# A change to a kernel

A Trainium2 kernel in raw Bass. Each change is traced through the code before it is run; then its result is given, and at the end why.

## The inputs

From the reference program:

~~~python
D_MODEL = 1024
BATCH = 1
SEQ = 512
DEPTH = 1
HGRN_HEADS = 4
HGRN_HEAD_DIM = 128
HGRN_WIDTH = HGRN_HEADS * HGRN_HEAD_DIM
HGRN_CHUNK = 64
FOX_HEADS = 8
FOX_HEAD_DIM = 64
FOX_WIDTH = FOX_HEADS * FOX_HEAD_DIM
FOX_QBLOCK = 128
PEER_HEADS = 8
PEER_DK = 256
PEER_DK_HALF = PEER_DK // 2
N_KEYS = 128
N_EXPERTS = N_KEYS * N_KEYS
PEER_TOPK = 16
PEER_CHUNK = 128
RMS_EPS = 1e-6
_IN_SIZES = (HGRN_WIDTH, HGRN_WIDTH, HGRN_WIDTH, HGRN_WIDTH,
             FOX_WIDTH, FOX_WIDTH, FOX_WIDTH, FOX_HEADS,
             D_MODEL, D_MODEL)
IN_WIDTH = sum(_IN_SIZES)
IN_SPLITS = tuple(int(v) for v in np.cumsum(_IN_SIZES)[:-1])
kernel_name = "hgrn2_fox_gated_peer_block"
_drawn_inputs = setup_inputs
def setup_inputs(seed: int = 0) -> dict:
    key = jax.random.key(seed)
    ks = jax.random.split(key, 16)
    f32 = jnp.float32
    nrm = lambda k, shape, s: jax.random.normal(k, shape, f32) * s
    return {
        "x": nrm(ks[0], (BATCH, SEQ, D_MODEL), 1.0),
        "norm_mix_w": 1.0 + nrm(ks[1], (DEPTH, D_MODEL), 0.02),
        "w_in": nrm(ks[2], (DEPTH, D_MODEL, IN_WIDTH), D_MODEL ** -0.5),
        "hgrn_lb_logits": nrm(ks[3], (DEPTH + 1, HGRN_WIDTH), 0.5),
        "hgrn_norm_w": 1.0 + nrm(ks[4], (DEPTH, HGRN_WIDTH), 0.02),
        "fox_f_bias": 2.0 + nrm(ks[5], (DEPTH, FOX_HEADS), 0.5),
        "w_branch_hgrn": nrm(ks[6], (DEPTH, HGRN_WIDTH, D_MODEL), HGRN_WIDTH ** -0.5),
        "w_branch_fox": nrm(ks[7], (DEPTH, FOX_WIDTH, D_MODEL), FOX_WIDTH ** -0.5),
        "w_out": nrm(ks[8], (DEPTH, D_MODEL, D_MODEL), D_MODEL ** -0.5),
        "norm_ffn_w": 1.0 + nrm(ks[9], (DEPTH, D_MODEL), 0.02),
        "peer_w_q": nrm(ks[10], (DEPTH, D_MODEL, PEER_HEADS * PEER_DK), D_MODEL ** -0.5),
        "peer_sub_keys": nrm(ks[11], (DEPTH, PEER_HEADS, 2, N_KEYS, PEER_DK_HALF), PEER_DK_HALF ** -0.5),
        "peer_u": nrm(ks[12], (DEPTH, N_EXPERTS, D_MODEL), D_MODEL ** -0.5),
        "peer_v": nrm(ks[13], (DEPTH, N_EXPERTS, D_MODEL), 0.5),
        "norm_final_w": 1.0 + nrm(ks[14], (D_MODEL,), 0.02),
    }
def setup_inputs(seed=0):
    import zlib
    import numpy as np
    out = dict(_drawn_inputs(seed))
    spreads = {}
    factors = {'hgrn_norm_w': 3.012, 'norm_final_w': 2.874}
    for name, (base, spread) in spreads.items():
        noise = np.random.default_rng([zlib.crc32(name.encode()), seed]).standard_normal(out[name].shape)
        drawn = base * np.exp(spread * noise) if base else spread * noise
        out[name] = __import__('jax').numpy.asarray(drawn.astype(out[name].dtype))
    for name, factor in factors.items():
        out[name] = (out[name] * factor).astype(out[name].dtype)
    return out
~~~

## The kernel

This version passes the check below. Parts that the changes do not touch are left out, as marked.

~~~python
import concourse.bass as bass
from concourse import mybir
from contextlib import ExitStack
F32 = mybir.dt.float32
F32R = mybir.dt.float32r
BF16 = mybir.dt.bfloat16
U32 = mybir.dt.uint32
ALU = mybir.AluOpType
ACT = mybir.ActivationFunctionType
AX = mybir.AxisListType
P = 128
D = 1024
T = 512
KD = D // P
NT = T // P
HH, HF = 4, 8
DHF = 64
FR = 64 + HF
PH = 8
NK = 128
NC = NK
TOPK = 16
# ... lines 23 to 25 left out
RAW, SPL, RING = 4, 8, 4
# ... lines 27 to 49 left out
HGRN_HALF = 64
# ... lines 51 to 64 left out
QUAD = 4
TS = 3
DT = T - P
S0 = TS * P
TILES = [3, 0, 1, 2]
SLOTS = PH * TOPK
ROWS = 6
NQUAD = DT // QUAD
HOTS = 4
# ... lines 74 to 101 left out
def build(nc, xT, w_in, w_ff, c_head, norm_mix, lb_logits, hgrn_norm, fox_bias, w_a, w_b, w_out, norm_ffn, w_q, keys,
# ... lines 103 to 108 left out
    def sb(ctx, name, shape, dt=F32):
        return ctx.enter_context(nc.sbuf_tensor(name, shape, dt))
    def sem(name):
        return outer.enter_context(nc.semaphore(name))
    with outer:
# ... lines 114 to 116 left out
        ab = sb(outer, "ab", [P, KD, T])
# ... lines 118 to 120 left out
        bank = [outer.enter_context(nc.psum_tensor(f"bank{i}", [P, T], F32)) for i in range(6)]
        x_rows = outer.enter_context(nc.psum_tensor("x_rows", [P, 2, T], F32))
# ... lines 123 to 173 left out
        def split_lo(eng, n):
            eng.wait_ge(hi_done, n + 1)
            eng.tensor_tensor(spl(n, 1, slice(0, W)), raw[:, n % RAW, :],
                              spl(n, 0, slice(0, W)).bitcast(F32), ALU.subtract).then_inc(lo_done, 1)
# ... lines 178 to 189 left out
        ctx = ExitStack()
        with ctx:
# ... lines 192 to 276 left out
            def gpsimd_mixers(pool):
# ... lines 278 to 294 left out
                for n in range(N_IN):
                    split_lo(pool, n + LEAD)
                    if n == FF0 + 1:
# ... lines 298 to 301 left out
                        pool.tensor_tensor(ff[:, 1, :], ff[:, 1, :], negc[:, :], ALU.add).then_inc(ff_abs, 1)
# ... lines 303 to 384 left out
            def scalar_mixers(act_e):
# ... lines 386 to 408 left out
                for n in range(N_IN):
                    if n >= EARLY and unit_of_step(n) is not None:
                        split_hi(act_e, unit_of_step(n))
                    p, part = divmod(n - FX_STEP0, 3)
# ... lines 413 to 417 left out
                    elif n < HI0:
# ... lines 419 to 421 left out
                        act_e.activation(lev[:, n % 2, :], ab[:, n - HQ0, :], ACT.Sigmoid).then_inc(sig_ready, 1)
# ... lines 423 to 452 left out
                    if n - 1 in ON_STEP:
                        h = ON_STEP.index(n - 1)
                        act_e.wait_ge(hg_post, EV * (h + 1))
                        act_e.activation(kk[:, h, :], ab[:, h, :], ACT.Square).then_inc(on_sq, 1)
# ... lines 457 to 460 left out
            def vector_mixers(dve):
# ... lines 462 to 474 left out
                for k in range(1, KD):
# ... lines 476 to 478 left out
                    dve.tensor_tensor(kc[:, 0, :], bank[6 + k % 2][:, :], kc[:, 0, :], ALU.add).then_inc(sum_ready, 1)
# ... lines 480 to 482 left out
                dve.tensor_tensor(lbt[:, 3, :], lbt[:, 1, :], lbt[:, 4, :], ALU.subtract).then_inc(lb_diff, 1)
# ... lines 484 to 495 left out
                def pre1(e):
# ... lines 497 to 506 left out
                    dve.tensor_tensor(o[:, :, 0, :], mid, c[:, :, 0, :], ALU.subtract).then_inc(hg_diff, 1)
# ... lines 508 to 563 left out
                def fox_out(p):
                    dve.wait_ge(fx_pv, p + 1)
                    dve.tensor_copy(ab[:, 4 + p, :], bank[7][:, :]).then_inc(fx_out, 1)
                for n in range(N_IN):
                    pr = pbank(n)
                    if n - 3 in ON_STEP:
                        h = ON_STEP.index(n - 3)
                        dve.wait_ge(on_mm, h + 1)
                        dve.tensor_scalar(cum[:, h, :], mean_bank(h), 1.0 / P, EPS,
                                          ALU.mult, ALU.add).then_inc(on_mean, 1)
# ... lines 574 to 581 left out
                    if n == N_IN - 1:
                        for k in range(KD):
                            dve.wait_ge(ab_hi, k + 1)
                            dve.tensor_tensor(abs_[:, 1, k, :], ab[:, k, :], abs_[:, 0, k, :].bitcast(F32),
                                              ALU.subtract).then_inc(ab_lo, 1)
# ... lines 587 to 612 left out
                    if HF0 < n <= HQ0:
                        f = n - 1
                        dve.wait_ge(f_sig, f + 1)
                        dve.tensor_scalar(cum[:, f, :], kk[:, f, :], lbt[:, 5, f:f + 1], lbt[:, 4, f:f + 1],
                                          ALU.mult, ALU.add).then_inc(f_ready, 1)
# ... lines 618 to 638 left out
                    if n == FF0 + 5:
                        dve.wait_ge(ff_log, 1)
                        dve.tensor_tensor_scan(negc[:, :], ff[:, 1, :], ff[:, 0, :], 0.0,
                                               ALU.mult, ALU.subtract).then_inc(ff_scan, 1)
# ... lines 643 to 647 left out
                    p, part = divmod(n - FX_STEP0, 3)
# ... lines 649 to 667 left out
            def tensor_mixers(pe):
                def project(n):
# ... lines 670 to 673 left out
                    if HI0 <= n < FF0:
                        i, s0 = n % 4, (n & ~3) % SPL
                        t = slice(i * P, (i + 1) * P)
                        half = spl_a if s0 < RING else spl_b
# ... lines 678 to 684 left out
                def half_blocks(b, k, q):
                    for i in range(T // HGRN_HALF):
                        c = slice(i * HGRN_HALF, (i + 1) * HGRN_HALF)
                        rows = slice(i % 2 * HGRN_HALF, (i % 2 + 1) * HGRN_HALF)
# ... lines 689 to 726 left out
                def fox_scores_mm(p):
# ... lines 728 to 742 left out
                    for i in (3, 2, 0, 1):
                        for a in range(2):
                            rows = slice(DHF * a, DHF * (a + 1))
# ... lines 746 to 773 left out
                for n in range(N_IN):
# ... lines 775 to 787 left out
                    p, part = divmod(n - FX_STEP0, 3)
# ... lines 789 to 801 left out
        ctx = ExitStack()
        with ctx:
            abs_ = sb(ctx, "ab_split", [P, 2, KD, T], F32R)
            gate = sb(ctx, "gate", [P, 2, 2, T])
            part = sb(ctx, "part", [P, 2, T])
# ... lines 807 to 862 left out
            def scalar_queries(act_e):
                for k in range(KD):
# ... lines 865 to 868 left out
                    act_e.activation(abs_[:, 0, k, :], ab[:, k, :], ACT.Copy).then_inc(ab_hi, 1)
# ... lines 870 to 898 left out
            def vector_queries(dve):
                for c in range(KD):
# ... lines 901 to 910 left out
                    dve.tensor_tensor(act[:, 1, c, :], mbuf[:, c % 2, :], act[:, 0, c, :].bitcast(F32),
                                      ALU.subtract).then_inc(m_lo, 1)
                for c in range(KD):
# ... lines 914 to 929 left out
                    dve.tensor_tensor(abs_[:, 1, c, :], mbuf[:, c % 2, :], abs_[:, 0, c, :].bitcast(F32),
                                      ALU.subtract).then_inc(hw_lo, 1)
                dve.wait_ge(h_ms, 1)
                dve.tensor_scalar(nb[:, 0, :], bank[6][:, :], 1.0 / D, EPS, ALU.mult, ALU.add).then_inc(h_mean, 1)
# ... lines 934 to 943 left out
                for j in range(NQ):
# ... lines 945 to 949 left out
                    if j < KD:
# ... lines 951 to 957 left out
                        dve.tensor_tensor(act[:, 1, j, :], mbuf[:, j % 2, :], act[:, 0, j, :].bitcast(F32),
                                          ALU.subtract).then_inc(x2_lo, 1)
# ... lines 960 to 962 left out
            def tensor_queries(pe):
# ... lines 964 to 996 left out
                def token_rows(k):
                    pe.wait_ge(x2_ready, k + 1)
                    nc.tensor.transpose(x_rows[:, k // 4, k % 4 * P:(k % 4 + 1) * P],
                                        mbuf[:, k % 2, S0:S0 + P], ident).then_inc(x2_tr, 1)
# ... lines 1001 to 1040 left out
        rows = sb(outer, "rows", [P, ROWS, D])
        aws = sb(outer, "aws", [P, 2, AWS, DT], F32R)
        expert = sb(outer, "expert", [P, SLOTS], U32)
        z_row = sb(outer, "z_row", [P, SLOTS])
        g_row = sb(outer, "g_row", [P, SLOTS])
        a_row = sb(outer, "a_row", [P, SLOTS])
# ... lines 1047 to 1050 left out
        row_in = [sem(f"row_in{i}") for i in range(ROWS)]
        row_used = sem("row_used")
        z_gelu, a_ready = sem("z_gelu"), sem("a_ready")
        def mix_gates(sp, part_no):
            half, c = part_no % 2, expert_chunk(4 * part_no)
            sp.dma_start(gates_in[:, half, :, :, :].rearrange("p b c t -> p b (c t)"),
                         dense_d[:, :, c * TB:(c + 4) * TB].rearrange("b p x -> p b x")) \
                .then_inc(mix_in[half], 16)
        def mix_gelu(sp, part_no):
            half, c = part_no % 2, expert_chunk(4 * part_no)
            for s in range(4):
                sp.wait_ge(gelu_stored[s], 16 * (c // 4 + 1))
            sp.dma_start(gelu_in[:, half, :, :], gelu_d[c:c + 4, :, :].rearrange("c p t -> p c t")) \
                .then_inc(mix_in[half], 16)
        def gather(pool, g):
            if g < SLOTS:
                pool.wait_ge(expert_ready, g // (2 * TOPK) + 1)
            if g >= ROWS:
                pool.wait_ge(row_used, g - ROWS + 1)
            s = g % SLOTS
            pool.indirect_dma_start(out=rows[:, g % ROWS, :], out_offset=None,
                                    in_=u_rows[:, :] if g < SLOTS else v_rows,
                                    in_offset=bass.IndirectOffsetOnAxis(ap=expert[:, s:s + 1], axis=0)) \
                .then_inc(row_in[g % ROWS], 16)
        def u_dot(dve, g, x):
            row = rows[:, g % ROWS, :]
            dve.wait_ge(row_in[g % ROWS], 16 * (g // ROWS + 1))
            dve.scalar_tensor_tensor(out=row, in0=row, scalar=1.0, in1=x, op0=ALU.mult, op1=ALU.mult,
                                     accum_out=z_row[:, g:g + 1]).then_inc(row_used, 1)
        ctx = ExitStack()
        with ctx:
            gl = sb(ctx, "gl", [P, 4, DT])
            lists = sb(ctx, "lists", [P, 8 * NK])
            knock = lists[:, 0:4 * NK]
            cand = lists[:, 4 * NK:8 * NK].rearrange("p (h a b) -> p h a b", h=2, a=TOPK)
            pick = lists[:, :].rearrange("p (l a b) -> p l a b", l=4, a=TOPK)
# ... lines 1087 to 1091 left out
            slot = sb(ctx, "slot", [P, 2, 3, PH, TOPK])
            expert_f = sb(ctx, "expert_f", [P, 2, TOPK])
            slot_t = sb(ctx, "slot_t", [P, 3, DT])
# ... lines 1095 to 1105 stand in the diff
            heads_read = sem("heads_read")
            z_free = sem("z_free")
            tk_shift, tk_exp, tk_slots, tk_tr = sem("tk_shift"), sem("tk_exp"), sem("tk_slots"), sem("tk_tr")
            tchain = sem("tchain")
            hot_ready, hotg_ready = sem("hot_ready"), sem("hotg_ready")
# ... lines 1111 to 1114 left out
                return bank[3][:, at:at + 4 * TOPK]
            iota = bank[3][:, 0:P]
            rank = small(P).bitcast(U32).rearrange("p (a s k) -> p a s k", a=2, s=2)
# ... lines 1118 to 1150 stand in the diff
            @block.sync
            def _(sp):
                def scores(m):
                    if m >= PAIRS:
                        sp.wait_ge(heads_read, m - PAIRS + 1)
# ... lines 1156 to 1164 left out
                for j in range(2 * NC):
# ... lines 1166 to 1168 left out
                    if j == GATES_MIX_AT[0]:
                        for half in range(2):
                            sp.wait_ge(stage_stored[half], 16 * (DT // TB // 2))
                    for part_no in range(2):
                        if GATES_MIX_AT[part_no] == j:
# ... lines 1174 to 1176 left out
                    if j == FINAL_W_AT:
                        sp.wait_ge(tk_slots, NT)
                        sp.dma_start(lists[:, :], norm_final).then_inc(final_in, 16)
                    part_no = (j - NC) // 4 + 2
                    if j >= NC and j % 4 == 2 and part_no < NC // 4:
                        sp.wait_ge(a_mult, 4 * (part_no - 2) + 4)
# ... lines 1183 to 1189 stand in the diff
                            sp.wait_ge(f_wide, i + 1)
                        else:
                            sp.wait_ge(f_out, i + 2)
                        sp.dma_start(y[i * P:(i + 1) * P, half * T:(half + 1) * T],
                                     rows[:, i, half * T:(half + 1) * T]).then_inc(stored, 16)
                sp.wait_ge(stored, 16 * (2 * TS + 1))
            @block.gpsimd
            def _(pool):
                for j in range(NC):
# ... lines 1199 to 1202 left out
                for g in range(len(GATHER_AT), 2 * SLOTS):
                    gather(pool, g)
            @block.scalar
            def _(act_e):
                def weight_hi(j):
                    act_e.wait_ge(a_mult, j + 1)
                    if j >= AWS:
                        act_e.wait_ge(unit_used, V0 + j - AWS + 1)
                    act_e.activation(aws[:, 0, j % AWS, :], aw[:, j % 2, :], ACT.Copy).then_inc(a_hi, 1)
                act_e.wait_ge(iota_in, 16)
                act_e.activation(iota, iota_f[:, :], ACT.Copy).then_inc(iota_ready, 1)
                for j in range(NC):
# ... lines 1215 to 1217 left out
                    kept = j >= NC - KEPT
                    if j == NC - KEPT:
                        for half in range(2):
                            act_e.wait_ge(stage_stored[half], 16 * (DT // TB // 2))
# ... lines 1222 to 1224 left out
                    act_e.activation(z, bank[j % 2][:, 0:DT], ACT.Gelu).then_inc(z_free, 1)
                    for q in range(NQUAD):
                        if QUAD_AT[q] != j:
                            continue
                        b, at = divmod(q * QUAD, TB)
# ... lines 1230 to 1232 left out
                        act_e.activation(stage[:, b % 2, :, at:at + QUAD],
                                         bank[4 + q % 2][:, :].rearrange("p (t c) -> p c t", t=QUAD),
                                         ACT.Copy).then_inc(quad_out, 1)
                        if at == TB - QUAD:
                            act_e.wait_ge(quad_out, q + 1)
                            act_e.dma_start(dense_d[b, :, :], stage[:, b % 2, :, :].rearrange("p c t -> p (c t)")) \
                                .then_inc(stage_stored[b % 2], 16)
                    for q in range(NQUAD):
                        if QUAD_AT[q] == j + 1:
# ... lines 1242 to 1248 stand in the diff
                        act_e.wait_ge(z_free, j + 1)
                        act_e.dma_start(gelu_d[j, :, :], gl[:, j % 4, :]).then_inc(gelu_stored[j % 4], 16)
                    for i in range(NT):
                        if EXP_AT[i] == j:
                            act_e.wait_ge(tk_shift, i + 1)
                            act_e.activation(slot[:, i % 2, 2, :, :], slot[:, i % 2, 2, :, :], ACT.Exp) \
                                .then_inc(tk_exp, 1)
                    if j == NC - 3:
                        act_e.wait_ge(row_used, SLOTS)
                        act_e.activation(a_row[:, :], z_row[:, :], ACT.Gelu).then_inc(z_gelu, 1)
                        weight_hi(0)
                        weight_hi(1)
                for j in range(NC):
                    if j + 2 < NC:
                        weight_hi(j + 2)
                    if V0 + LEAD + j < N_UNITS:
# ... lines 1265 to 1271 stand in the diff
                            .then_inc(f_root, 1)
# ... lines 1273 to 1279 stand in the diff
                    act_e.activation(fin[:, i, ROOT:ROOT + 1], fin[:, i, SUM_SQ1:SUM_SQ1 + 1], ACT.Sqrt,
                                     bias=fin[:, i, BIAS:BIAS + 1], scale=1.0 / D).then_inc(f_root, 1)
                    act_e.wait_ge(f_inv, i + 2)
                    act_e.activation(rows[:, i, 0:T], rows[:, ROWS - 1, 0:T] if i % 2 else rows[:, ROWS - 2, 0:T],
                                     ACT.Copy, scale=fin[:, i, INV:INV + 1]).then_inc(f_wide, 1)
            @block.vector
            def _(dve):
                count = [0]
                made = [0, 0]
                def mark(ins):
                    count[0] += 1
                    ins.then_inc(tchain, 1)
                def settle(hold=False):
                    dve.wait_ge(tchain, count[0])
                    if hold:
                        dve.nop(nofuse=True)
                def dots(n):
                    for g in range(made[0], made[0] + n):
                        u_dot(dve, g, x_rows[:, :, :].rearrange("p b t -> p (b t)"))
                    made[0] += n
                def quads(n):
                    for q in range(made[1], made[1] + n):
# ... lines 1302 to 1311 stand in the diff
                        return n * (x + 1) // PIECES - n * x // PIECES
                    if m % 4 == 0 and m and x == 2:
                        normalise(m // 4 - 1)
                    quads(share(PAIR_QUADS[m]))
                    dots(share(PAIR_DOTS[m]))
                def top16(lists, n, m, x):
                    rest = [knock[:, l * n:(l + 1) * n] for l in range(len(lists))]
                    for values, index, src in lists:
                        ins = dve.max(values[:, 0:8], src)
                    mark(ins)
                    fill(m, x)
                    settle(hold=True)
                    for values, index, src in lists:
                        dve.max_index(index[:, 0:8], values[:, 0:8], src)
                    for (values, index, src), left in zip(lists, rest):
                        ins = dve.match_replace(left, values[:, 0:8], src, LOWEST)
                    mark(ins)
                    fill(m, x + 1)
                    settle(hold=True)
                    for (values, index, src), left in zip(lists, rest):
                        ins = dve.max(values[:, 8:16], left)
                    mark(ins)
                    fill(m, x + 2) if len(lists) == 4 else None
                    settle(hold=True)
                    for (values, index, src), left in zip(lists, rest):
                        ins = dve.max_index(index[:, 8:16], values[:, 8:16], left)
                    mark(ins)
                def retrieve_pair(i, p):
# ... lines 1340 to 1375 left out
                    mark(ins)
                    fill(m, 7)
                    settle(hold=True)
                def expert_rows(p):
                    h = slice(2 * p, 2 * p + 2)
                    mark(dve.scalar_tensor_tensor(out=expert_f[:, :, :], in0=slot[:, 0, 0, h, :],
                                                  scalar=float(NC), in1=slot[:, 0, 1, h, :],
                                                  op0=ALU.mult, op1=ALU.add))
                    settle()
                    dve.tensor_copy(expert[:, 2 * p * TOPK:(2 * p + 2) * TOPK],
                                    expert_f[:, :, :].rearrange("p h k -> p (h k)")).then_inc(expert_ready, 1)
                def shift(i):
                    dve.tensor_tensor(slot[:, i % 2, 2, :, :], pair_v[:, i % 2, :, :],
                                      pair_v[:, i % 2, :, 0:1].to_broadcast([P, PH, TOPK]), ALU.subtract) \
                        .then_inc(tk_shift, 1)
                def normalise(i):
                    e = slot[:, i % 2, 2, :, :]
                    dve.wait_ge(tk_exp, i + 1)
                    mark(dve.tensor_reduce(gsum[:, 0, :], e, AX.X, ALU.add))
                    settle()
                    mark(dve.reciprocal(gsum[:, 1, :], gsum[:, 0, :]))
                    settle()
                    gates = e if i else g_row[:, :].rearrange("p (h k) -> p h k", h=PH)
                    dve.tensor_tensor(gates, e, gsum[:, 1, :].unsqueeze(2).to_broadcast([P, PH, TOPK]), ALU.mult) \
                        .then_inc(tk_slots, 1)
                def slots_out(i):
                    if i == 0:
# ... lines 1403 to 1410 stand in the diff
                    if j % 4 == 0:
                        dve.wait_ge(mix_in[half], 16 + 32 * (j // 8))
                    if j < KEPT:
                        dve.wait_ge(z_free, NC - KEPT + j + 1)
                    if j >= 2:
                        dve.wait_ge(a_lo, j - 1)
                    dve.tensor_tensor(aw[:, j % 2, :].rearrange("p (b t) -> p b t", t=TB),
                                      gelu_in[:, half, j % 4, :].rearrange("p (b t) -> p b t", t=TB),
                                      gates_in[:, half, :, j % 4, :], ALU.mult).then_inc(a_mult, 1)
                def weight_lo(j):
                    dve.wait_ge(a_hi, j + 1)
                    dve.tensor_tensor(aws[:, 1, j % AWS, :], aw[:, j % 2, :], aws[:, 0, j % AWS, :].bitcast(F32),
# ... lines 1423 to 1440 stand in the diff
                    for p in range(PH // 2):
                        if i and p == 1:
                            slots_out(i - 1)
                        retrieve_pair(i, p)
                        if i == 0:
                            expert_rows(p)
                    shift(i)
                quads(8)
                dots(4)
                normalise(NT - 1)
                dots(2)
                slots_out(NT - 1)
                for step in range(16):
                    quads(2)
                    dots(2 + step % 2)
                dots(SLOTS - made[0])
                assert made == [SLOTS, NQUAD], made
                weight(0)
                weight(1)
                weight_lo(0)
                weight_lo(1)
                dve.wait_ge(z_gelu, 1)
                dve.tensor_tensor(a_row[:, :], a_row[:, :], g_row[:, :], ALU.mult) \
                    .then_inc(a_ready, 1)
                dve.wait_ge(a_ready, 1)
                dve.wait_ge(lo_done, V0 + LEAD)
                for j in range(NC):
                    if j + 2 < NC:
                        weight(j + 2)
                    for s in range(min(SLOTS, j * SLOTS // ROW_STEPS), min(SLOTS, (j + 1) * SLOTS // ROW_STEPS)):
                        add_row(SLOTS + s)
                    if j + 2 < NC:
                        weight_lo(j + 2)
                    if V0 + LEAD + j < N_UNITS:
# ... lines 1475 to 1481 stand in the diff
                                          ALU.mult, ALU.add).then_inc(f_bias, 1)
                    if j == NC - 2:
                        dve.wait_ge(final_in, 16)
# ... lines 1485 to 1492 stand in the diff
                        dve.wait_ge(f_wide, 1)
                    dve.wait_ge(f_sq, 2 * i + 2)
                    dve.tensor_scalar(fin[:, i, BIAS:BIAS + 1], fin[:, i, SUM_SQ0:SUM_SQ0 + 1], 1.0 / D, EPS,
                                      ALU.mult, ALU.add).then_inc(f_bias, 1)
                    dve.tensor_tensor(wide, out_bank[i][0][:, :], final_w[:, 0, :], ALU.mult)
                    dve.wait_ge(f_root, i + 2)
                    dve.reciprocal(fin[:, i, INV:INV + 1], fin[:, i, ROOT:ROOT + 1]).then_inc(f_inv, 1)
                    dve.wait_ge(f_inv, i + 2)
                    dve.scalar_tensor_tensor(out=rows[:, i, T:2 * T], in0=out_bank[i][1][:, :],
                                             scalar=fin[:, i, INV:INV + 1], in1=final_w[:, 1, :],
                                             op0=ALU.mult, op1=ALU.mult).then_inc(f_out, 1)
            @block.tensor
            def _(pe):
                def residual(out, tile, last):
# ... lines 1507 to 1513 stand in the diff
                        d = slice(half * T, (half + 1) * T)
                        t = slice(i * P, (i + 1) * P)
                        ins = passes(out_bank[i][half][:, :], aws[:, 0, j % AWS, t], aws[:, 1, j % AWS, t],
                                     spl(V0 + j, 0, d), spl(V0 + j, 1, d), False, j == NC - 1)
                        if j == NC - 1:
# ... lines 1519 to 1523 left out
                for j in range(NC):
# ... lines 1525 to 1528 left out
                    unit_product(bank[j % 2][:, 0:DT], n, act, cols=slice(0, DT)).then_inc(unit_used, 1)
                    for q in range(NQUAD):
                        if QUAD_AT[q] != j:
                            continue
                        pe.wait_ge(hotg_ready, q + 1)
# ... lines 1534 to 1541 stand in the diff
                            pe.wait_ge(tk_slots, i + 1)
                            for a in range(3):
                                ins = nc.tensor.transpose(bank[2][:, a * P:(a + 1) * P],
                                                          slot[:, i % 2, a, :, :].rearrange("p h k -> p (h k)"), ident)
                            ins.then_inc(tk_tr, 1)
                pe.wait_ge(quad_out, NQUAD)
                residual(out_bank[0], 0, False)
                residual(out_bank[1], 1, False)
                pe.wait_ge(row_used, SLOTS)
                residual([x_rows[:, 0, :], x_rows[:, 1, :]], TS, True).then_inc(row_h, 1)
                for j in range(NC - LAST):
                    expert_ready_for(j)
                    for i in range(TS):
                        if j == 0 and i == 2:
                            pe.wait_ge(z_free, NC)
                            residual(out_bank[2], 2, False)
                        ins = expert_product(j, i)
                    ins.then_inc(unit_used, 1)
                for i in range(TS):
                    for j in range(NC - LAST, NC):
                        if i == 0:
                            expert_ready_for(j)
                        expert_product(j, i)
def kernel(x, norm_mix_w, w_in, hgrn_lb_logits, hgrn_norm_w, fox_f_bias, w_branch_hgrn, w_branch_fox,
# ... lines 1566 to 1582 left out
    w_ff, c_head, bias = np.zeros((D, P), np.float32), np.zeros((FR, HF, P), np.float32), np.zeros((FR, 1), np.float32)
# ... lines 1584 to 1617 left out
~~~

## The check

Each version is built for the chip and then run in the instruction-level simulator with its race detector on. The run must end, and the outputs must be finite and agree with the reference within bounds. A version can fail by a data race, a semaphore race, a deadlock, NaN or inf, wrong values, a read of memory that it has not written, or a refusal by the build. The simulator fills memory that was never written with NaN and refuses most reads of bytes that still belong to an earlier tile.

## Change 1, to the kernel above

~~~diff
--- before.py
+++ after.py
@@ -1095,11 +1095,15 @@
             iota_f = sb(ctx, "iota_f", [P, P])
             scb = sb(ctx, "scb", [P, PAIRS, 2, 2, NK])
             aw = scb[:, :, :, :, :].rearrange("p m h s k -> p (m h s k)")[:, 0:2 * DT].rearrange("p (j t) -> p j t", j=2)
-            hot = sb(ctx, "hot", [P, HOTS, 2, QUAD, NK])
-            hot_words = hot[:, :, :, :, :].rearrange("p q s t k -> p (q s t k)")
-            acc = hot_words[:, 0:2 * D].rearrange("p (h d) -> p h d", h=2)
+            hot = sb(ctx, "hot", [P, HOTS, 2, QUAD, NK], F32R)
+            def hot_lo(q):
+                part, k = q % HOTS // 2, QUAD * (q % 2)
+                return act[:, part, k:k + QUAD, S0:S0 + P]
+            def token_words(tile):
+                return ab[:, :, tile * P:(tile + 1) * P]
+            acc = [token_words(TS), token_words(0)]
+            square = token_words(1)
             final_w = lists[:, :].rearrange("p (h d) -> p h d", h=2)
-            square = hot_words[:, 2 * D:3 * D].rearrange("p (h d) -> p h d", h=2)
             fin = sb(ctx, "fin", [P, NT, 6])
             iota_in, iota_ready = sem("iota_in"), sem("iota_ready")
             sc_loaded = [sem(f"sc_loaded{i}") for i in range(PAIRS)]
@@ -1118,33 +1122,34 @@
             key_f = small(P + 4 * TOPK).rearrange("p (a s k) -> p a s k", a=2, s=2)
             top_v0 = bank[3][:, P + 8 * TOPK:P + 10 * TOPK].rearrange("p (a k) -> p a k", a=2)
             gsum = bank[3][:, P + 10 * TOPK:P + 10 * TOPK + 2 * PH].rearrange("p (s h) -> p s h", s=2)
+            gate_lo = bank[3][:, 3 * P:4 * P]
             GATES_MIX_AT = [119, 122]
             FINAL_W_AT = 96
             SCORES_AT = [0, 0, 0, 8, 14, 19, 24, 30, 35, 41, 46, 52, 58, 64, 70, 76]
-            EXP_AT = [18, 39, 61, 87]
-            SLOTS_AT = [None, 41, 63, 92]
+            EXP_AT = [18, 39, 67, 96]
+            SLOTS_AT = [None, 41, 70, 100]
             GATHER_AT = [4, 4, 4, 5, 5, 5, 6, 9, 10, 11, 12, 13, 14, 15, 16, 18, 19, 20, 20, 21, 23, 24, 25, 25,
                          26, 27, 28, 29, 30, 31, 31, 32, 33, 34, 35, 36, 37, 37, 38, 39, 40, 41, 42, 43, 44, 45,
-                         47, 48, 49, 50, 52, 53, 54, 55, 57, 58, 59, 61, 62, 63, 64, 66, 68, 69, 70, 73, 75, 77,
-                         79, 80, 82, 83, 84, 86, 90, 90, 91, 91, 92, 92, 93, 93, 94, 95, 95, 96, 96, 98, 98, 99,
-                         99, 100, 101, 101, 102, 102, 103, 103, 104, 104, 105, 105, 106, 106, 107, 107, 108, 108,
-                         109, 109, 110, 110, 111, 111, 112, 112, 113, 113, 114, 114, 115, 115, 116, 116, 117, 117,
-                         118, 118]
+                         47, 48, 50, 52, 54, 55, 57, 60, 61, 63, 64, 67, 68, 70, 72, 74, 76, 78, 79, 82, 83, 85,
+                         86, 89, 91, 92, 94, 95, 98, 98, 99, 99, 100, 100, 101, 101, 102, 102, 103, 103, 104, 104,
+                         105, 105, 106, 106, 107, 107, 108, 108, 109, 109, 110, 110, 111, 111, 112, 112, 113, 113,
+                         114, 114, 115, 115, 116, 116, 117, 117, 118, 118, 119, 119, 120, 120, 121, 121, 122, 122,
+                         123, 123, 124, 124]
             PAIR_DOTS = [0, 2, 4, 4, 6, 6, 6, 6, 6, 4, 4, 4, 4, 4, 4, 4]
             PAIR_QUADS = [0, 0, 0, 0, 0, 0, 0, 0, 0, 8, 8, 8, 8, 8, 8, 8]
             PIECES = 8
-            QUAD_AT = [47, 48, 49, 49, 50, 50, 51, 52, 52, 53, 54, 54, 55, 55, 56, 57, 58, 58, 59, 60, 60, 61, 62,
-                       62, 63, 64, 64, 65, 65, 66, 67, 68, 68, 69, 70, 70, 71, 71, 73, 74, 75, 76, 77, 78, 79, 80,
-                       81, 82, 83, 83, 84, 85, 85, 86, 87, 88, 88, 89, 89, 90, 90, 91, 91, 92, 94, 94, 95, 96, 97,
-                       97, 98, 99, 100, 100, 101, 102, 103, 103, 104, 104, 105, 105, 106, 106, 108, 108, 109, 109,
-                       110, 110, 111, 111, 113, 113, 114, 114]
+            QUAD_AT = [47, 48, 49, 50, 51, 51, 53, 54, 55, 55, 56, 57, 58, 59, 60, 61, 62, 63, 63, 64, 65, 66, 67,
+                       68, 69, 70, 71, 72, 73, 73, 75, 76, 77, 78, 78, 79, 80, 81, 82, 83, 84, 85, 86, 86, 87, 88,
+                       89, 90, 91, 92, 93, 94, 94, 95, 96, 97, 98, 98, 99, 99, 100, 100, 101, 101, 102, 102, 103,
+                       103, 104, 105, 106, 106, 107, 107, 108, 109, 110, 110, 111, 111, 112, 112, 113, 114, 115,
+                       115, 116, 116, 117, 117, 118, 119, 120, 120, 121, 121]
             a_mult, a_hi, a_lo = sem("a_mult"), sem("a_hi"), sem("a_lo")
             bank_final, row_h, final_in = sem("bank_final"), sem("row_h"), sem("final_in")
             row_sum, f_sq, f_bias, f_root, f_inv, f_wide, f_out, stored = (
                 sem("row_sum"), sem("f_sq"), sem("f_bias"), sem("f_root"), sem("f_inv"), sem("f_wide"),
                 sem("f_out"), sem("stored"))
             out_bank = [bank[2:4], bank[4:6], bank[0:2]]
-            row_bank = x_rows[:, :, :].rearrange("p b t -> p (b t)")
+            row_bank = x_rows[:, :, :].rearrange("p b (k t) -> p (b k) t", k=4)
             SUM_SQ0, SUM_SQ1, BIAS, ROOT, INV = range(5)
             ROW_STEPS = 122
             block = ctx.enter_context(nc.Block())
@@ -1183,7 +1188,7 @@
                         mix_gates(sp, part_no)
                         mix_gelu(sp, part_no)
                 sp.wait_ge(f_out, 1)
-                sp.dma_start(y[S0:S0 + P, :], acc[:, 0, :]).then_inc(stored, 16)
+                sp.dma_start(y[S0:S0 + P, :].rearrange("p (k t) -> p k t", k=KD), acc[0]).then_inc(stored, 16)
                 for i in range(TS):
                     for half in range(2):
                         if half == 0:
@@ -1242,7 +1247,8 @@
                             act_e.wait_ge(hot_ready, q + 1)
                             for t in range(QUAD):
                                 col = q * QUAD + t
-                                ins = act_e.activation(hot[:, q % HOTS, 1, t, :], hot[:, q % HOTS, 1, t, :],
+                                ins = act_e.activation(hot[:, q % HOTS, 1, t, :],
+                                                       hot[:, q % HOTS, 1, t, :].bitcast(F32),
                                                        ACT.Copy, scale=slot_t[:, 2, col:col + 1])
                             ins.then_inc(hotg_ready, 1)
                     if not kept:
@@ -1265,7 +1271,7 @@
                         split_hi(act_e, V0 + LEAD + j)
                     if j == NC - 3:
                         act_e.wait_ge(row_sum, 1)
-                        act_e.activation(square[:, :, :].rearrange("p h d -> p (h d)"), acc[:, 0, :], ACT.Square,
+                        act_e.activation(square, acc[0], ACT.Square,
                                          accum_out=fin[:, TS, SUM_SQ0:SUM_SQ0 + 1]).then_inc(f_sq, 1)
                         act_e.wait_ge(f_bias, 1)
                         act_e.activation(fin[:, TS, ROOT:ROOT + 1], fin[:, TS, BIAS:BIAS + 1], ACT.Sqrt) \
@@ -1273,7 +1279,8 @@
                 for i in range(TS):
                     for half in range(2):
                         act_e.wait_ge(bank_final, 2 * i + half + 1)
-                        act_e.activation(square[:, half, :], out_bank[i][half][:, :], ACT.Square,
+                        act_e.activation(square[:, 4 * half:4 * half + 4, :],
+                                         out_bank[i][half][:, :].rearrange("p (k t) -> p k t", k=4), ACT.Square,
                                          accum_out=fin[:, i, half:half + 1]).then_inc(f_sq, 1)
                     act_e.wait_ge(f_sq, 2 * i + 3)
                     act_e.wait_ge(f_bias, i + 2)
@@ -1302,10 +1309,14 @@
                         if q >= HOTS:
                             dve.wait_ge(quad_done, q - HOTS + 1)
                         cols = slice(q * QUAD, (q + 1) * QUAD)
-                        dve.tensor_tensor(hot[:, q % HOTS, :, :, :],
-                                          iota.unsqueeze(1).unsqueeze(1).to_broadcast([P, 2, QUAD, NK]),
-                                          slot_t[:, 0:2, cols].unsqueeze(3).to_broadcast([P, 2, QUAD, NK]),
-                                          ALU.is_equal).then_inc(hot_ready, 1)
+                        mark(dve.tensor_tensor(hot[:, q % HOTS, :, :, :],
+                                               iota.unsqueeze(1).unsqueeze(1).to_broadcast([P, 2, QUAD, NK]),
+                                               slot_t[:, 0:2, cols].unsqueeze(3).to_broadcast([P, 2, QUAD, NK]),
+                                               ALU.is_equal))
+                        settle()
+                        low = gate_lo[:, q * QUAD % P:q * QUAD % P + QUAD]
+                        dve.tensor_tensor(hot_lo(q), hot[:, q % HOTS, 1, :, :].bitcast(F32),
+                                          low.unsqueeze(2).to_broadcast([P, QUAD, NK]), ALU.mult).then_inc(hot_ready, 1)
                     made[1] += n
                 def fill(m, x):
                     def share(n):
@@ -1403,8 +1414,10 @@
                         return
                     dve.wait_ge(tk_tr, i)
                     cols = slice(TILES[i] * P, (TILES[i] + 1) * P)
-                    mark(dve.tensor_copy(slot_t[:, :, cols],
-                                         bank[2][:, 0:3 * P].rearrange("p (a t) -> p a t", a=3)))
+                    mark(dve.tensor_copy(slot_t[:, 2, cols].bitcast(F32R), bank[2][:, 2 * P:3 * P]))
+                    dve.tensor_copy(slot_t[:, 0:2, cols], bank[2][:, 0:2 * P].rearrange("p (a t) -> p a t", a=2))
+                    settle()
+                    mark(dve.tensor_tensor(gate_lo, bank[2][:, 2 * P:3 * P], slot_t[:, 2, cols], ALU.subtract))
                     settle()
                 def weight(j):
                     half = j // 4 % 2
@@ -1423,18 +1436,18 @@
                                       ALU.subtract).then_inc(a_lo, 1)
                 def add_row(g):
                     s = g - SLOTS
-                    row = rows[:, g % ROWS, :]
+                    row = rows[:, g % ROWS, :].rearrange("p (k t) -> p k t", k=KD)
                     dve.wait_ge(row_in[g % ROWS], 16 * (g // ROWS + 1))
                     if s == 0:
                         dve.wait_ge(row_h, 1)
-                        dve.scalar_tensor_tensor(out=acc[:, 0, :], in0=row, scalar=a_row[:, 0:1], in1=row_bank,
+                        dve.scalar_tensor_tensor(out=acc[0], in0=row, scalar=a_row[:, 0:1], in1=row_bank,
                                                  op0=ALU.mult, op1=ALU.add).then_inc(row_used, 1)
                     elif s == 1:
-                        dve.tensor_scalar(acc[:, 1, :], row, a_row[:, 1:2], None, ALU.mult).then_inc(row_used, 1)
+                        dve.tensor_scalar(acc[1], row, a_row[:, 1:2], None, ALU.mult).then_inc(row_used, 1)
                     else:
                         dve.wait_ge(row_used, g - 1)
-                        dve.scalar_tensor_tensor(out=acc[:, s % 2, :], in0=row, scalar=a_row[:, s:s + 1],
-                                                 in1=acc[:, s % 2, :], op0=ALU.mult, op1=ALU.add) \
+                        dve.scalar_tensor_tensor(out=acc[s % 2], in0=row, scalar=a_row[:, s:s + 1],
+                                                 in1=acc[s % 2], op0=ALU.mult, op1=ALU.add) \
                             .then_inc(row_used, 1)
                 dve.wait_ge(iota_ready, 1)
                 for i in range(NT):
@@ -1475,7 +1488,7 @@
                         split_lo(dve, V0 + LEAD + j)
                     if j == NC - 4:
                         dve.wait_ge(row_used, 2 * SLOTS)
-                        dve.tensor_tensor(acc[:, 0, :], acc[:, 0, :], acc[:, 1, :], ALU.add).then_inc(row_sum, 1)
+                        dve.tensor_tensor(acc[0], acc[0], acc[1], ALU.add).then_inc(row_sum, 1)
                     if j == NC - 3:
                         dve.wait_ge(f_sq, 1)
                         dve.tensor_scalar(fin[:, TS, BIAS:BIAS + 1], fin[:, TS, SUM_SQ0:SUM_SQ0 + 1], 1.0 / D, EPS,
@@ -1485,8 +1498,9 @@
                         dve.wait_ge(f_root, 1)
                         dve.reciprocal(fin[:, TS, INV:INV + 1], fin[:, TS, ROOT:ROOT + 1]).then_inc(f_inv, 1)
                         dve.wait_ge(f_inv, 1)
-                        dve.scalar_tensor_tensor(out=acc[:, 0, :], in0=acc[:, 0, :], scalar=fin[:, TS, INV:INV + 1],
-                                                 in1=lists[:, :], op0=ALU.mult, op1=ALU.mult).then_inc(f_out, 1)
+                        dve.scalar_tensor_tensor(out=acc[0], in0=acc[0], scalar=fin[:, TS, INV:INV + 1],
+                                                 in1=lists[:, :].rearrange("p (k t) -> p k t", k=KD),
+                                                 op0=ALU.mult, op1=ALU.mult).then_inc(f_out, 1)
                 for i in range(TS):
                     wide = rows[:, ROWS - 1, 0:T] if i % 2 else rows[:, ROWS - 2, 0:T]
                     if i == 2:
@@ -1507,7 +1521,7 @@
                     for k in range(KD):
                         ins = nc.tensor.matmul(out[k // 4][:, k % 4 * P:(k % 4 + 1) * P],
                                                ab[:, k, tile * P:(tile + 1) * P], ident,
-                                               start=k % 4 == 0, stop=last and k % 4 == 3)
+                                               start=k % 4 == 0, stop=last and k % 4 == 3, is_transpose=True)
                     return ins
                 def expert_product(j, i):
                     for half in range(2):
@@ -1534,8 +1548,11 @@
                         if q >= 2:
                             pe.wait_ge(quad_out, q - 1)
                         for t in range(QUAD):
-                            ins = nc.tensor.matmul(bank[4 + q % 2][:, t * P:(t + 1) * P], hot[:, q % HOTS, 0, t, :],
-                                                   hot[:, q % HOTS, 1, t, :], start=True, stop=True)
+                            out = bank[4 + q % 2][:, t * P:(t + 1) * P]
+                            nc.tensor.matmul(out, hot[:, q % HOTS, 0, t, :], hot[:, q % HOTS, 1, t, :],
+                                             start=True, stop=False)
+                            ins = nc.tensor.matmul(out, hot[:, q % HOTS, 0, t, :], hot_lo(q)[:, t, :],
+                                                   start=False, stop=True)
                         ins.then_inc(quad_done, 1)
                     for i in range(1, NT):
                         if SLOTS_AT[i] == j:
~~~

### Trace

1. The diff in order.
   - `hot` becomes F32R with the same element count. `hot_lo(q)` is new, in `act[:, part, k:k+4, S0:S0+P]`. `acc` and `square` move from `hot` to `ab` token tiles 3, 0 and 1.
   - `gate_lo` is new at bank 3, columns 384:512.
   - `EXP_AT`, `SLOTS_AT`, `GATHER_AT` and `QUAD_AT` are later. `GATES_MIX_AT` stays [119, 122]. `row_bank` gets a 3-D view.
   - SP: the store of `acc[0]` is rearranged.
   - ACT: the `hot` input is bitcast, and the `square` views change.
   - DVE: `quads` gets a marked op, a `settle` and the `hot_lo` product. `slots_out` rounds the gate and writes `gate_lo`. `add_row` and the final row use `acc[...]` views.
   - PE: `residual` uses `is_transpose=True`, and each quad block has two matmuls.

2. Do the new `ab` tiles overwrite data still to be read? PE issues `residual(out_bank[0], 0, ...)`, `residual(out_bank[1], 1, ...)`, then tile TS with `.then_inc(row_h, 1)`. The Trainium skill's tensor engine page says matmuls complete in program order. `add_row` with s == 0 does `dve.wait_ge(row_h, 1)` before it writes tile 3, and s == 1 (tile 0) follows. `square` (tile 1) follows `row_sum`. Tile 2, read later, is not overwritten. The row_h wait closes it.

3. Shapes: `row` is [128, 8, 128], `row_bank` is (2·4, 128), and `acc[0]` is [128, 8, 128], so d = 128k + t everywhere. `square[:, 4*half:4*half+4, :]` matches the 512 columns of one bank. These agree.

4. `hot_lo` slots: q=0 gives part 0, k 0; q=1 part 0, k 4; q=2 part 1, k 0; q=3 part 1, k 4; q=4 returns to q=0's place after `quad_done >= 1`. `unit_product` reads `act` with `cols=slice(0, DT)`, so columns 384:512 are outside its read. PE reads `hot_lo` after `hotg_ready`, which follows `hot_ready`, which the `hot_lo` product now carries. The chain is whole.

5. `gate_lo` space: iota takes 0:128, rank 128:192, key_f 192:256, top_v0 256:288, gsum 288:304 and gate_lo 384:512. These are disjoint. It holds only one tile, so are all 32 quads of a tile made before the next `slots_out`? `slots_out(1)` runs before m=9. Pairs 9 to 12 make 4·8 = 32. `slots_out(2)` runs before m=13. Pairs 13 to 15 make 24, and `quads(8)` brings 64 before `slots_out(3)`. The last 16·2 make 96. The count fits exactly.

6. Operands: the `hot_lo` product takes one SBUF and one PSUM input, and so does the `gate_lo` subtraction. Neither has two PSUM inputs. Bank 3 is rewritten by `residual` only after `quad_out >= 96`, which follows every `gate_lo` read. Bank 2 is retransposed after `tk_slots`, which DVE raises later than the settled subtraction of the previous tile.

7. `residual` as a transpose: the data is the first operand and `ident` the second, as in `nc.tensor.transpose`. The output is fp32. The Trainium skill's PSUM page says an fp32 transpose set the has_written bit, so the following `expert_product` adds. In the quads, `start=True` clears only bits, and the pair hi then lo of one column block is adjacent, so the sums stand.

8. Now the new `QUAD_AT`. Its rows hold 23, 23, 21, 18 and 11 entries, 96 in all. The end is 118, 119, 120, 120, 121, 121, so q=91 is at 119, q=92 and 93 at 120, q=94 and 95 at 121. Formerly the last was at 114. Who waits for the last quad by position?
   - ACT, at the head of its iteration: `if j == NC - KEPT:` then `act_e.wait_ge(stage_stored[half], 16 * (DT // TB // 2))` for both halves. That value is all DT//TB blocks stored.
   - SP, at j = 119: the same wait before the gates of the mix.

9. What is KEPT? Its definition is left out, but printed lines bound it. `weight(j)` waits `mix_in[half] >= 16 + 32 * (j // 8)` when j % 4 == 0. For j=0 and j=4 that is 16, one DMA per half, and the next user of each half needs 48, two DMAs more. Each mixing part has `mix_gates` (16) and `mix_gelu` (16). So parts 0 and 1 get their gates by DMA and no gelu DMA. Their eight chunks in `gelu_in` can come only from ACT. The line `if j < KEPT: dve.wait_ge(z_free, NC - KEPT + j + 1)` orders exactly those, and `if not kept:` skips the DRAM store. With two halves of four chunks, KEPT is 8 and NC − KEPT is 120.

10. ACT by hand. At j=119 it copies out q=91. At j=120 it reaches the `stage_stored` wait before the loop `if QUAD_AT[q] != j: continue`. The last block b = DT//TB − 1 is stored only when `at == TB - QUAD`, for q=95, by ACT's own `act_e.dma_start(dense_d[b, :, :], ...)` after `quad_out >= 96`. At j=120 `quad_out` can be at most 92. The store for q=95 stands in ACT's own stream at j=121, behind the wait. Does any other engine raise `stage_stored`? The only printed increment is that DMA of ACT. One half's count therefore stays 16 short, and ACT cannot move.

11. Did the earlier version escape? Its q=95 sat at 114, so at j=120 ACT had already issued every store and the wait was met. The new list crosses the line 114 < 120.

12. Consequences: PE at j=120 and 121 waits for `hotg_ready` of the late quads, `z_free` stays short of 128, and SP at j=119 waits for the same `stage_stored`. DVE's wait on `quad_done` or on the gelu of `z_row` also never ends. Nothing can clear a counter, so all engines stop.

13. Remaining places: `EXP_AT` 67 and 96 and `SLOTS_AT` 70 and 100 keep exponent before transposes, and the first quad of tile 2 (q=64) falls at 101, after 100. q=32, the first of tile 1, is at 76, after 70. These close.

14. Weighing: the buffers, banks and arithmetic hold. The one fault is ACT waiting at j=120 for a store it issues only at j=121. It holds on every schedule. It rests on KEPT = 8, drawn from the `mix_in` counts. The forecast is that the run stops in a deadlock.

Verdict before the run: it deadlocks (chance of passing: 12 in 100).

### Result

The version deadlocked.

~~~text
DeadlockException: Deadlock detected!
simulate(): machine quiescent with 25 timeline(s) still parked — deadlock:
  core 0 I-11292: parked on SemWait { wait: SyncWait { sync_type: semaphore, id: 205, ant_name: Some("row_in0"), wait_mode: sem_ge_imm, wait_value: Some(336), wait_reg: None }, receive_overhead_ns: 7 }
  core 0 I-16646: parked on SemWait { wait: SyncWait { sync_type: semaphore, id: 227, ant_name: Some("hotg_ready"), wait_mode: sem_ge_imm, wait_value: Some(95), wait_reg: None }, receive_overhead_ns: 12 }
  core 0 I-5209: parked on SemWait { wait: SyncWait { sync_type: semaphore, id: 231, ant_name: Some("stage_stored1"), wait_mode: sem_ge_imm, wait_value: Some(96), wait_reg: None }, receive_overhead_ns: 0 }
  core 0 I-6535: parked on SemWait { wait: SyncWait { sync_type: semaphore, id: 106, ant_name: Some("hi_done"), wait_mode: sem_ge_imm, wait_value: Some(203), wait_reg: None }, receive_overhead_ns: 35 }
[cut]
~~~

## Trying a fix

Step 10 found it: `stage_stored1` at 96 needs block 11, stored after q=95. PE's `hotg_ready` 95 is q=94 at step 121, which ACT never scales. `row_in0` 336 is dot 120; `hi_done` 203 likely holds Pool. The message is cut. The last `QUAD_AT` entries must stay below 120.

~~~diff
--- before.py
+++ after.py
@@ -1142,6 +1142,6 @@
                        68, 69, 70, 71, 72, 73, 73, 75, 76, 77, 78, 78, 79, 80, 81, 82, 83, 84, 85, 86, 86, 87, 88,
                        89, 90, 91, 92, 93, 94, 94, 95, 96, 97, 98, 98, 99, 99, 100, 100, 101, 101, 102, 102, 103,
-                       103, 104, 105, 106, 106, 107, 107, 108, 109, 110, 110, 111, 111, 112, 112, 113, 114, 115,
-                       115, 116, 116, 117, 117, 118, 119, 120, 120, 121, 121]
+                       103, 104, 105, 106, 106, 107, 107, 108, 109, 110, 110, 111, 111, 112, 112, 113, 113, 114,
+                       114, 115, 115, 116, 116, 117, 117, 118, 118, 119, 119]
             a_mult, a_hi, a_lo = sem("a_mult"), sem("a_hi"), sem("a_lo")
             bank_final, row_h, final_in = sem("bank_final"), sem("row_h"), sem("final_in")
~~~

The list keeps 96 entries and at most two quads a step. q=95 is copied out and stored at 119, before ACT's wait at 120. Quads 94 and 95 follow 111 dots, whose last gather stands at 116; ACT scales them at 118. The failing run reached PE step 121, so SP's wait at 119 likely starves nothing earlier. A race or wrong value in the new low product could still show. Chance of passing: 85 in 100.

The patched version passed the check.

The run confirms the cure; the patched version was not run on a chip. The patch moves q = 83 to 95 one or two steps earlier, so the last store stands at j = 119, and it keeps the rest of the change. SP's wait at j = 119 starved nothing, and the new low product showed no race or wrong value. Naming Pool for `hi_done` stays a guess at left-out lines.

## Why change 1 failed

The rule comes from the code's program order, and the Trainium skill's PSUM page calls ScalarE's queue strict FIFO: an engine cannot pass a wait whose increment stands later in its own stream. The old `QUAD_AT` ended at 114, so every block's store was issued before the wait at `if j == NC - KEPT:`. A chip would hang too (not run).

The trace in hindsight. The forecast was right, and step 10 decided it. Step 12 is false twice. "PE at j=120 and 121 waits for `hotg_ready`": at 120 it needs 93 and 94, both given by ScalarE's iteration 119; it parks in 121. "DVE's wait on `quad_done` or on the gelu": the last quad needs `quad_done` 92, which is met; VectorE stops at a dot, since 114 dots stand before `dots(SLOTS - made[0])`. Step 13 is false in "q=64) falls at 101" (102) and "q=32 ... is at 76" (77); both still follow their `SLOTS_AT`. KEPT = 8 in step 9 rested on a left-out definition; a stall with `hotg_ready` at 94 fits only NC − KEPT = 120.

To carry over. When a schedule table is stretched, compare its last entries with every fixed iteration at which the same engine waits for the work's completion, and count what that engine has issued by then.
